# A change to a kernel

A Trainium2 kernel in raw Bass. Each change is traced through the code before it is run; then its result is given, and at the end why.

## The inputs

From the reference program:

~~~python
D_MODEL = 1024
BATCH = 1
SEQ = 1024
DEPTH = 1
HEAD_DIM = 64
CONV_WIDTH = D_MODEL // 2
CONV_K = 3
N_Q_HEADS = (D_MODEL // 2) // HEAD_DIM
N_KV_HEADS = 2
Q_PER_KV = N_Q_HEADS // N_KV_HEADS
ATTN_WIDTH = N_Q_HEADS * HEAD_DIM
KV_WIDTH = N_KV_HEADS * HEAD_DIM
MIX_WIDTH = CONV_WIDTH + ATTN_WIDTH
IN_WIDTH = 3 * CONV_WIDTH + ATTN_WIDTH + 2 * KV_WIDTH
WINDOW = 128
BLOCK = 128
N_BUCKETS = 32
MAX_DISTANCE = 128
N_EXPERTS = 32
TOP_K = 4
D_FF = D_MODEL
SWIGLU_LIMIT = 7.0
SWIGLU_ALPHA = 1.702
MOE_BLOCK = 128
EPS = 1e-5
kernel_name = "hymba_conv_swa_sink_t5_moe_block"
_drawn_inputs = setup_inputs
def setup_inputs(seed: int = 0) -> dict:
    key = jax.random.key(seed)
    ks = jax.random.split(key, 20)
    f32 = jnp.float32
    nrm = lambda k, shape, s: jax.random.normal(k, shape, f32) * s
    return {
        "x": nrm(ks[0], (BATCH, SEQ, D_MODEL), 1.0),
        "norm_mix": 1.0 + nrm(ks[1], (DEPTH, D_MODEL), 0.02),
        "w_in": nrm(ks[2], (DEPTH, D_MODEL, IN_WIDTH), D_MODEL ** -0.5),
        "b_in": nrm(ks[3], (DEPTH, IN_WIDTH), 0.02),
        "conv_w": nrm(ks[4], (DEPTH, CONV_K, CONV_WIDTH), CONV_K ** -0.5),
        "q_norm": 1.0 + nrm(ks[5], (DEPTH, HEAD_DIM), 0.02),
        "k_norm": 1.0 + nrm(ks[6], (DEPTH, HEAD_DIM), 0.02),
        "sinks": nrm(ks[7], (DEPTH, N_Q_HEADS), 1.0),
        "rel_bias": nrm(ks[8], (N_BUCKETS, N_Q_HEADS), 0.1),
        "out_norm_conv": 1.0 + nrm(ks[9], (DEPTH, CONV_WIDTH), 0.02),
        "out_norm_attn": 1.0 + nrm(ks[10], (DEPTH, ATTN_WIDTH), 0.02),
        "w_out": nrm(ks[11], (DEPTH, MIX_WIDTH, D_MODEL), MIX_WIDTH ** -0.5),
        "b_out": nrm(ks[12], (DEPTH, D_MODEL), 0.02),
        "norm_ffn": 1.0 + nrm(ks[13], (DEPTH, D_MODEL), 0.02),
        "w_router": nrm(ks[14], (DEPTH, D_MODEL, N_EXPERTS), D_MODEL ** -0.5),
        "b_router": nrm(ks[15], (DEPTH, N_EXPERTS), 0.01),
        "w1": nrm(ks[16], (DEPTH, N_EXPERTS, D_MODEL, 2 * D_FF), D_MODEL ** -0.5),
        "b1": nrm(ks[17], (DEPTH, N_EXPERTS, 2 * D_FF), 0.02),
        "w2": nrm(ks[18], (DEPTH, N_EXPERTS, D_FF, D_MODEL), D_FF ** -0.5),
        "b2": nrm(ks[19], (DEPTH, N_EXPERTS, D_MODEL), 0.02),
    }
def setup_inputs(seed=0):
    import zlib
    import numpy as np
    out = dict(_drawn_inputs(seed))
    spreads = {}
    factors = {'sinks': 5.325, 'b1': 6.852, 'b2': 7.921}
    for name, (base, spread) in spreads.items():
        noise = np.random.default_rng([zlib.crc32(name.encode()), seed]).standard_normal(out[name].shape)
        drawn = base * np.exp(spread * noise) if base else spread * noise
        out[name] = __import__('jax').numpy.asarray(drawn.astype(out[name].dtype))
    for name, factor in factors.items():
        out[name] = (out[name] * factor).astype(out[name].dtype)
    return out
~~~

## The kernel

This version passes the check below. Parts that the changes do not touch are left out, as marked.

~~~python
from contextlib import ExitStack
import numpy as np
import concourse.bass as bass
from concourse import mybir
ALU = mybir.AluOpType
ACT = mybir.ActivationFunctionType
F32 = mybir.dt.float32
BF16 = mybir.dt.bfloat16
I32 = mybir.dt.int32
U32 = mybir.dt.uint32
AX_X = mybir.AxisListType.X
P = 128
D = 1024
S = 1024
NB = S // P
KD = D // P
CW = 512
CC = CW // P
HD = 64
NH = 8
HALF = NH // 2
NKV = 2
AW = NH * HD
KVW = NKV * HD
# ... lines 25 to 28 left out
NE = 32
# ... lines 30 to 40 left out
PW = 256
# ... lines 42 to 46 left out
C_ID, C_TRI, C_IOTA, C_ONES, C_E, C_PART, C_TOK, C_HOT = 0, 128, 256, 512, 640, 672, 673, 721
# ... lines 48 to 74 left out
    def __init__(self, sem, unit=1, credit=0):
        self.sem, self.unit, self.credit = sem, unit, credit
# ... lines 77 to 79 left out
class Steps:
    def __init__(self, sem, per):
        self.sem, self.per, self.n = sem, per, 0
    def did(self, ins):
        ins.then_inc(self.sem, 1)
        self.n += 1
    def value(self, t):
        return t * self.per + self.n
# ... lines 88 to 91 left out
def head_of(s):
    return HALF * (s // HALF) + 2 * (s % 2) + s % HALF // 2
def mixer(nc, x_rows, out_rows, h2_rows, rel_rows, norm_mix, w_in, b_in, conv_w, q_norm, k_norm, sinks,
          rel_bias, out_norm_conv, out_norm_attn, w_out, b_out, norm_ffn, w_router, b_router, const,
          cst, tri_b, ones_b, picked, gates, before):
    ident = cst[:, C_ID:C_ID + P]
    with ExitStack() as ctx:
        def sb(name, shape, dt=F32):
            return ctx.enter_context(nc.sbuf_tensor(name, shape, dt))
        def ps(name, shape):
            return ctx.enter_context(nc.psum_tensor(name, shape, F32))
        all_sems = []
        def sem(name):
            all_sems.append(ctx.enter_context(nc.semaphore(name)))
            return all_sems[-1]
        credited = []
        def event(name, unit=1, credit=0):
            e = Event(sem(name), unit, credit)
            if credit:
                credited.append(e)
            return e
        w_in_sb = sb("w_in_sb", [P, KD, IN_W])
        w_out_sb = sb("w_out_sb", [P, KD, D])
        w_router_sb = sb("w_router_sb", [P, KD, NE])
        norm_ffn_row = sb("norm_ffn_row", [P, D])
# ... lines 117 to 121 left out
        attn_g_col = vectors[:, 36:40]
        q_norm_col = vectors[:, 40:41]
        k_norm_col = vectors[:, 41:42]
        b_qkv_row = sb("b_qkv_row", [P, AW + 2 * KVW])
        b_out_row = sb("b_out_row", [P, D])
        b_router_row = sb("b_router_row", [P, NE])
        q_scale_col = sb("q_scale_col", [P, 1])
        sink_row = sb("sink_row", [P, NH])
        rel_bias_sb = sb("rel_bias_sb", [NBUCKET, NH])
# ... lines 131 to 141 stand in the diff
        qk_sq = sb("qk_sq", [P, AW + KVW])
        qn = sb("qn", [P, AW])
        kn = sb("kn", [P, NKV, 2, HD])
        qT = sb("qT", [P, NH // 2, P])
        kT = sb("kT", [P, NKV, 2, P])
        v_keys = sb("v_keys", [P, 2, KVW])
        conv_u = sb("conv_u", [P, 2, P])
        conv_x = sb("conv_x", [P, CC, P + 2])
        conv_t = sb("conv_t", [P, 3, P])
        conv_y = sb("conv_y", [P, CC, P])
# ... lines 152 to 164 stand in the diff
        best_i = sb("best_i", [P, 8], U32)
        hot = sb("hot", [P, TOP_K, NE])
        hot_g = sb("hot_g", [P, TOP_K, NE])
        used = [0]
# ... lines 169 to 171 left out
        ss_x, ms_x, rstd_x = cols(1), cols(1), cols(1)
        ss_qk, ms_qk, rstd_qk = cols(NH + NKV), cols(NH + NKV), cols(NH + NKV)
        top, neg_top, sink_gap, sink_exp = cols(NH), cols(NH), cols(NH), cols(NH)
        row_sum, denom, rdenom = cols(NH), cols(NH), cols(NH)
        ss_ca, ms_ca, rstd_ca = cols(2), cols(2), cols(2)
        ss_f, ms_f, rstd_f = cols(1), cols(1), cols(1)
# ... lines 178 to 181 left out
        conv_ss = sb("conv_ss", [P, P])
        ps_q = ps("ps_q", [P, 512])
        ps_kv = ps("ps_kv", [P, 512])
        ps_c = ps("ps_c", [P, 2, 512])
        ps_s = ps("ps_s", [P, 2048])
# ... lines 187 to 192 stand in the diff
        qkv_w_loaded = [sem(f"qkv_w_loaded{i}") for i in range(2)]
        conv_w_loaded = [sem(f"conv_w_loaded{c}") for c in range(CC)]
        out_w_loaded = sem("out_w_loaded")
        cleared = sem("buffers_cleared")
# ... lines 197 to 207 left out
        x_squared = event("x_squared")
# ... lines 209 to 216 left out
        v_ready = event("v_ready")
# ... lines 218 to 222 left out
        conv_done = [event(f"conv_done{c}") for c in range(CC)]
        u_ready = [event(f"u_ready{c}") for c in range(CC)]
        conv_out = [event(f"conv_out{c}", 1, 1) for c in range(CC)]
        conv_squared = event("conv_squared")
        conv_scaled = event("conv_scaled")
        conv_summed = event("conv_summed")
        qk_turned = event("qk_turned")
        k_shifted = event("k_shifted")
        qT_ready = event("qT_ready")
        scored = [event(f"scored_{i}") for i in ("first", "second")]
# ... lines 233 to 246 stand in the diff
        res_loaded = event("res_loaded", 16)
        res_biased = event("res_biased")
        conv_mixed = event("conv_mixed")
        attn_mixed = event("attn_mixed")
        x1_ready = event("x1_ready", 1, 1)
        x1_squared = event("x1_squared")
# ... lines 253 to 258 left out
        parts_read = event("parts_read")
        conv_joined = event("conv_joined")
        routed = event("routed")
        logits_read = event("logits_read", 1, 1)
# ... lines 263 to 269 stand in the diff
        ctx.callback(clear_sems, nc, all_sems)
        block = ctx.enter_context(nc.Block())
        early = [
            (rel_const, const[:, C_HOT:C_W]),
            (rel_bias_sb[:], rel_bias),
            (sink_row[:], sinks[0].partition_broadcast(P)),
            (cst[:], const[:, 0:C_HOT]),
            (vector_rows[0:8, :], norm_mix.rearrange("o (k p) -> (o k) p", p=P)),
# ... lines 278 to 284 stand in the diff
            (vector_rows[41:42, HD:P], k_norm),
        ]
        late = [
# ... lines 288 to 293 left out
        def wait(eng, e, t):
            eng.wait_ge(e.sem, e.of(t))
        @block.sync
        def _(sp):
            w_rows = w_in[0].rearrange("(k p) n -> p k n", p=P)
            sp.dma_start(x_in[:], x_rows[0:P, :]).then_inc(x_loaded.sem, 16)
            for dst, src in early:
                sp.dma_start(dst, src).then_inc(early_loaded, 16)
            for i in range(2):
                part = slice(i * KD // 2, (i + 1) * KD // 2)
                sp.dma_start(w_in_sb[:, part, QKV0:IN_W], w_rows[:, part, QKV0:IN_W]).then_inc(qkv_w_loaded[i], 16)
            sp.dma_start(b_qkv_row[:], b_in[0, QKV0:IN_W].partition_broadcast(P)).then_inc(qkv_b_loaded, 16)
            sp.wait_ge(rel_made, 1)
            sp.dma_start(rel_rows, rel_row).then_inc(rel_stored, 16)
            def load_conv_w(c):
                for j in range(3):
                    first = j * CW + c * P
                    sp.dma_start(w_in_sb[:, :, first:first + P], w_rows[:, :, first:first + P]).then_inc(conv_w_loaded[c], 16)
            load_conv_w(0)
            sp.wait_ge(rel_stored, 16)
            slanted = bass.AP(tensor=rel_rows.tensor, offset=0, ap=[[1, P], [REL_W, NH], [1, 2 * P]])
            sp.dma_start(probs[:], slanted).then_inc(bias_loaded, 16)
            for c in range(1, CC):
# ... lines 317 to 323 stand in the diff
            def load_residual(t):
                wait(sp, x1_ready, t - 1)
                sp.dma_start(x_res[:], x_rows[bass.ds(t * P, P), :]).then_inc(res_loaded.sem, 16)
            with sp.Fori(0, NB - 1) as t:
# ... lines 328 to 331 left out
        def _(pool):
# ... lines 333 to 336 left out
            nc.gpsimd.memset(v_keys[:], 0.0).then_inc(cleared, 1)
# ... lines 338 to 341 left out
            def rsqrt(mean, t, src, dst, done):
                wait(pool, mean, t)
                nc.gpsimd.tensor_tensor(dst, src, minus_half[:, 0:src.shape[1]], ALU.pow).then_inc(done.sem, 1)
# ... lines 345 to 348 left out
            def add_taps_pool(t, c):
# ... lines 350 to 354 left out
                pool.wait_ge(pstep.sem, pstep.value(t))
                pstep.did(nc.gpsimd.tensor_tensor(conv_t[:, 1, :], conv_t[:, 2, :], conv_t[:, 1, :], ALU.add))
                pool.wait_ge(pstep.sem, pstep.value(t))
                nc.gpsimd.tensor_tensor(conv_t[:, 2, :], conv_t[:, 1, :], conv_t[:, 0, :], ALU.add).then_inc(tapped[c].sem, 1)
            def one_block(t, more, first=False):
# ... lines 360 to 362 left out
                if first:
                    wait(pool, biased[1], t)
                    nc.gpsimd.tensor_tensor(bias_all[:, :, 0:P], bias_prev[:],
                                            cst[:, C_ONES:C_ONES + P].unsqueeze(1).broadcast_to([P, NH, P]),
                                            ALU.mult).then_inc(bias_switched, 1)
                add_taps_pool(t, 3)
                for i in range(CC):
                    wait(pool, conv_out[i], t)
                wait(pool, conv_mixed, t - 1)
                nc.gpsimd.tensor_tensor(conv_s[:], conv_y[:], conv_g_col.unsqueeze(2).broadcast_to([P, CC, P]),
# ... lines 373 to 384 left out
                one_block(t, True)
            one_block(NB - 1, False)
        @block.scalar
# ... lines 388 to 394 stand in the diff
                wait(act, qk_ready, n)
                nc.scalar.activation(qk_sq[:], qk[:], ACT.Square).then_inc(qk_squared.sem, 1)
            def add_u_bias(t, c):
                wait(act, conv_done[c], t)
                if c < 2:
                    wait(act, conv_out[c + 2], t - 1)
                else:
# ... lines 402 to 407 stand in the diff
            square_qk(0)
            act.wait_ge(scale_made, 1)
# ... lines 410 to 416 stand in the diff
                nc.scalar.activation(kT[:, :, 1, :], ps_s[:, 512:512 + 2 * P].rearrange("p (v k) -> p v k", v=2),
# ... lines 418 to 439 stand in the diff
                for i in range(2):
                    wait(act, h2_turned[i], t)
                    nc.scalar.copy(h2T[:, 4 * i:4 * i + 4, :], ps_s[:, 512 * i:512 * i + 512].rearrange(
                        "p (k q) -> p k q", k=4)).then_inc(h2T_ready[i].sem, 1)
                wait(act, parts_routed, t)
                nc.scalar.copy(route_parts[:], ps_parts).then_inc(parts_read.sem, 1)
# ... lines 446 to 448 left out
                nc.scalar.activation(exp4, best[:, 0:TOP_K], ACT.Exp, bias=neg_best,
                                     accum_out=sum4).then_inc(best_exped.sem, 1)
# ... lines 451 to 455 left out
        def _(dve):
            def mean(ss, ms, width):
                return nc.vector.tensor_scalar(ms, ss, 1.0 / width, EPS, ALU.mult, ALU.add)
            def x_to_mean(n):
                wait(dve, x_squared, n)
                mean(ss_x, ms_x, D).then_inc(x_mean.sem, 1)
            def read_hT(n, i):
                wait(dve, x_turned[i], n)
                nc.vector.tensor_tensor(hT[:, 4 * i:4 * i + 4, :],
                                        ps_c[:, i, :].rearrange("p (k q) -> p k q", k=4),
                                        norm_mix_col[:, 4 * i:4 * i + 4].unsqueeze(2).broadcast_to([P, 4, P]),
                                        ALU.mult).then_inc(hT_ready[i].sem, 1)
            def read_qkv(n):
# ... lines 469 to 473 left out
                nc.vector.tensor_copy(v_keys[:, 0, :], v_keys[:, 1, :]).then_inc(v_shifted.sem, 1)
                wait(dve, v_shifted, n)
                nc.vector.tensor_tensor(v_keys[:, 1, :], ps_kv[:, KVW:2 * KVW], b_qkv_row[:, AW + KVW:],
                                        ALU.add).then_inc(v_ready.sem, 1)
            def norm_qk(n):
# ... lines 479 to 482 left out
                mean(ss_qk, ms_qk, HD).then_inc(qk_mean.sem, 1)
# ... lines 484 to 492 left out
            def gate_input(t, c):
                wait(dve, conv_done[c], t)
                wait(dve, u_ready[c], t)
                nc.vector.scalar_tensor_tensor(out=conv_x[:, c, 2:], in0=ps_c[:, c % 2, P:2 * P],
                                               scalar=b_in_col[:, CC + c:CC + c + 1], in1=conv_u[:, c % 2, :],
                                               op0=ALU.add, op1=ALU.mult).then_inc(gated[c].sem, 1)
            def add_taps(t, c):
                wait(dve, gated[c], t)
                then_wait(t, nc.vector.tensor_scalar(conv_t[:, 0, :], conv_x[:, c, 2:], conv_w_col[:, 2, c:c + 1],
                                                     None, ALU.mult))
                then_wait(t, nc.vector.scalar_tensor_tensor(
                    out=conv_t[:, 1, :], in0=conv_x[:, c, 1:P + 1], scalar=conv_w_col[:, 1, c:c + 1],
                    in1=conv_t[:, 0, :], op0=ALU.mult, op1=ALU.add))
                nc.vector.scalar_tensor_tensor(
                    out=conv_t[:, 2, :], in0=conv_x[:, c, 0:P], scalar=conv_w_col[:, 0, c:c + 1],
                    in1=conv_t[:, 1, :], op0=ALU.mult, op1=ALU.add).then_inc(tapped[c].sem, 1)
            def gate_output(t, c):
                wait(dve, tapped[c], t)
                nc.vector.scalar_tensor_tensor(out=conv_y[:, c, :], in0=ps_c[:, c % 2, 0:P], scalar=b_in_col[:, c:c + 1],
                                               in1=conv_t[:, 2, :], op0=ALU.add, op1=ALU.mult).then_inc(conv_out[c].sem, 1)
            def then_wait(t, ins):
                vstep.did(ins)
                dve.wait_ge(vstep.sem, vstep.value(t))
            def add_bias(t, i):
                part = slice(i * HALF, (i + 1) * HALF)
                nc.vector.tensor_tensor(probs[:, part, :], ps_heads[:, part, :], bias_all[:, part, :],
                                        ALU.add).then_inc(biased[i].sem, 1)
            def find_top(t, i):
                part = slice(i * HALF, (i + 1) * HALF)
                then_wait(t, nc.vector.tensor_tensor(top[:, part], denom[:, part], sink_slots[:, part], ALU.max))
# ... lines 523 to 528 stand in the diff
            nc.vector.tensor_copy(sink_slots[:].rearrange("p (g b a) -> p g b a", g=2, b=2),
                                  sink_row[:].rearrange("p (g a b) -> p g b a", g=2, b=2)).then_inc(slots_made, 1)
            nc.vector.tensor_copy(rel_bias_slots[:].rearrange("p (g b a) -> p g b a", g=2, b=2),
                                  rel_bias_sb[:].rearrange("p (g a b) -> p g b a", g=2, b=2)).then_inc(slots_made, 1)
            dve.wait_ge(rel_summed, 1)
            nc.vector.tensor_tensor(rel_row, ps_s[0:NH, 0:REL_W], rel_const[0:NH, REL_W:2 * REL_W],
                                    ALU.add).then_inc(rel_made, 1)
            dve.wait_ge(vectors_turned, 1)
            nc.vector.tensor_copy(vectors[:], ps_s[:, 512:554]).then_inc(vectors_ready, 1)
# ... lines 538 to 544 left out
            nc.vector.tensor_copy(bias_prev[:], ps_heads[:, :, 0:P]).then_inc(bias_flipped, 1)
            nc.vector.tensor_copy(bias_all[:, :, P:2 * P], ps_heads[:, :, P:2 * P]).then_inc(bias_flipped, 1)
            dve.wait_ge(bias_flipped, 2)
            nc.vector.tensor_copy(tri_b[:], cst[:, C_TRI:C_TRI + P])
            nc.vector.tensor_copy(ones_b[:], cst[:, C_ONES:C_ONES + P])
# ... lines 550 to 605 stand in the diff
                wait(dve, conv_mixed, t)
# ... lines 607 to 612 stand in the diff
                wait(dve, attn_mixed, t)
                nc.vector.scalar_tensor_tensor(out=x1[:], in0=ps_s[:, D:2 * D], scalar=rstd_ca[:, 1:2],
                                               in1=x1[:], op0=ALU.mult, op1=ALU.add).then_inc(x1_ready.sem, 1)
                if more:
                    read_hT(t + 1, 1)
                wait(dve, x1_squared, t)
                mean(ss_f, ms_f, D).then_inc(f_mean.sem, 1)
                wait(dve, f_rstd, t)
                nc.vector.scalar_tensor_tensor(out=h2[:], in0=x1[:], scalar=rstd_f, in1=norm_ffn_row[:],
# ... lines 622 to 633 left out
                then_wait(t, nc.vector.tensor_tensor(
                    hot[:], cst[:, C_E:C_E + NE].unsqueeze(1).broadcast_to([P, TOP_K, NE]),
                    best_f[:, 0:TOP_K].unsqueeze(2).broadcast_to([P, TOP_K, NE]), ALU.is_equal))
                then_wait(t, nc.vector.tensor_reduce(picked[:, bass.ds(t, 1), :].rearrange("p o e -> p (o e)"),
                                                     hot[:].rearrange("p k e -> p e k"), AX_X, ALU.max))
# ... lines 639 to 642 left out
                then_wait(t, nc.vector.reciprocal(rsum4, sum4))
                then_wait(t, nc.vector.tensor_scalar(gate4, exp4, rsum4, None, ALU.mult))
                then_wait(t, nc.vector.tensor_tensor(hot_g[:], hot[:], gate4.unsqueeze(2).broadcast_to([P, TOP_K, NE]),
# ... lines 646 to 654 left out
        def _(pe):
# ... lines 656 to 659 left out
            def project_q(n):
                for k in range(KD):
# ... lines 662 to 664 left out
                    pe.matmul(ps_q[:], hT[:, k, :], w_in_sb[:, k, QKV0:QKV0 + AW], start=(k == 0), stop=(k == KD - 1))
            def project_kv(n, ks=range(KD)):
                for k in ks:
                    last = pe.matmul(ps_kv[:, 0:2 * KVW], hT[:, k, :], w_in_sb[:, k, QKV0 + AW:IN_W],
# ... lines 669 to 671 left out
            def route_quarters(t):
                for r in range(2):
                    wait(pe, h2T_ready[r], t)
                    for g in range(4):
                        k = 4 * r + g
                        last = pe.matmul(ps_parts[g * NE:(g + 1) * NE, :], w_router_sb[:, k, :], h2T[:, k, :],
                                         start=(r == 0), stop=(r == 1), tile_position=(0, g * NE))
                last.then_inc(parts_routed.sem, 1)
            def project_conv(t, c, parts=range(3)):
                pe.wait_ge(conv_w_loaded[c], 48)
                for j in parts:
                    for k in range(KD):
                        first = j * CW + c * P
                        last = pe.matmul(ps_c[:, c % 2, j * P:(j + 1) * P], w_in_sb[:, k, first:first + P],
# ... lines 686 to 706 stand in the diff
                      start=True, stop=True).then_inc(rel_summed, 1)
            pe.transpose(ps_s[:, 512:554], vector_rows, ident[0:42, 0:42]).then_inc(vectors_turned, 1)
            wait(pe, x_normed, 0)
# ... lines 710 to 715 left out
            for i in range(4):
                last = pe.matmul(ps_s[:, i * 512:(i + 1) * 512], rel_const[:, 2 * REL_W:], probs[:, 2 * i:2 * i + 2, :].rearrange(
                    "p h k -> p (h k)"), start=True, stop=True)
# ... lines 719 to 725 stand in the diff
                    pe.transpose(ps_s[:, i * P:(i + 1) * P], qn[:, i * P:(i + 1) * P], ident)
                for i in range(NKV):
# ... lines 728 to 735 stand in the diff
                    h = head_of(s)
                    a = HD * (h % 2)
                    last = pe.matmul(ps_heads[:, s, :], qT[a:a + HD, h // 2, :],
                                     kT[a:a + HD, h // (NH // NKV), :, :].rearrange("p j k -> p (j k)"),
# ... lines 740 to 781 stand in the diff
                    project_q(t + 1)
                wait(pe, h2_ready, t)
                for i in range(2):
                    for k in range(4 * i, 4 * i + 4):
                        last = pe.transpose(ps_s[:, k * P:(k + 1) * P], h2[:, k * P:(k + 1) * P], ident)
# ... lines 787 to 794 left out
                last = pe.matmul(ps_route, route_parts[:], cst[:, C_STACK:C_STACK + NE], start=True, stop=True)
# ... lines 796 to 799 left out
def experts(nc, h2_rows, out_rows, w1, b1, w2, b2, cst, tri_b, ones_b, picked, gates, before):
    ident = cst[:, C_ID:C_ID + P]
    ones = cst[:, C_ONES:C_ONES + P]
# ... lines 803 to 806 left out
    with ExitStack() as ctx:
        def sb(name, shape, dt=F32):
            return ctx.enter_context(nc.sbuf_tensor(name, shape, dt))
        def ps(name, shape):
            return ctx.enter_context(nc.psum_tensor(name, shape, F32))
        def sem(name):
            return ctx.enter_context(nc.semaphore(name))
        credited = []
        def event(name, unit=1, credit=0):
            e = Event(sem(name), unit, credit)
            if credit:
                credited.append(e)
            return e
        def wait(eng, e, t):
            eng.wait_ge(e.sem, e.of(t))
# ... lines 822 to 867 left out
        earlier = sb("earlier", [P, P])
        order = sb("order", [P, P], BF16)
        ends = sb("ends", [1, len(SIZES)], I32)
        ended, started, first, held, size, past = (sb(n, [P, 1]) for n in ("ended", "started", "first", "held", "size", "past"))
# ... lines 872 to 889 left out
        rstep = Steps(sem("routing_step"), 0)
# ... lines 891 to 955 left out
        def _(sp):
            def load_pieces(i, e):
                w, first = (w1, 2 * i * PW) if 2 * i < P1 else (w2, (2 * i - P1) * PW)
                src = w[0, e, :, first:first + 2 * PW].rearrange("o (k p) f -> p (o k) f", p=P)
                sp.dma_start(w_slot[:, i, :, :], src).then_inc(w_loaded[i].sem, 16)
            sp.wait_ge(pool_moved.sem, 32)
            sp.wait_ge(rows_moved.sem, 16)
            wide, narrow_jobs = job_counts(sp)
            with sp.If(wide > 0):
                with sp.Fori(0, wide) as q:
                    e = expert_of(sp, q)
                    for i in range(LOADS):
                        wait(sp, w_used[i], q - 1)
                        load_pieces(i, bass.ds(e, 1))
            with sp.If(narrow_jobs > 0):
                with sp.Fori(0, narrow_jobs) as t:
                    q = t + wide
                    e = expert_of(sp, q)
                    for i in range(LOADS):
                        wait(sp, w_used[i], q - 1)
                        load_pieces(i, bass.ds(e, 1))
                        if i == W1_LOADS - 1:
                            wait(sp, hid_read[W1_LOADS - 1], t - 1)
                            src = b1[0, bass.ds(e, 1), :].rearrange("o f -> (o f)")
                            sp.dma_start(b1_row[:], src.partition_broadcast(P)).then_inc(b1_loaded.sem, 16)
                    wait(sp, out_read[1], t - 1)
                    src = b2[0, bass.ds(e, 1), :].rearrange("o f -> (o f)")
                    sp.dma_start(b2_row[:], src.partition_broadcast(P)).then_inc(b2_loaded.sem, 16)
        @block.gpsimd
        def _(pool):
            pool.dma_start(y_rows[0:NE, 0, :], b1[0, :, 0:D]).then_inc(pool_moved.sem, 16)
            pool.dma_start(y_rows[0:NE, 1, :], b1[0, :, D:2 * D]).then_inc(rows_moved.sem, 16)
# ... lines 988 to 1006 left out
            def get(done, i, n):
                nc.gpsimd.indirect_dma_start(
                    out=x_got[0:n, i, :], out_offset=None, in_=h2_rows,
                    in_offset=bass.IndirectOffsetOnAxis(ap=idx_next[0:n, i:i + 1], axis=0)).then_inc(done.sem, 16)
# ... lines 1011 to 1052 left out
        def _(act):
            nc.scalar.copy(iota_b[:], cst[:, C_IOTA:C_IOTA + CAP]).then_inc(counters_copied, 1)
            nc.scalar.copy(entry[:, :, 0], cst[:, C_TOK:C_TOK + NB]).then_inc(counters_copied, 1)
            nc.scalar.copy(entry[:, :, 1], cst[:, C_TOK + NB:C_TOK + 2 * NB]).then_inc(counters_copied, 1)
            for bank in ps_flat:
                nc.scalar.activation(bank, cst[:, 0:2 * CAP], ACT.Copy, scale=0.0).then_inc(units_cleared, 1)
            act.wait_ge(biases_read, 3)
            def wide_job(q):
                e = expert_of(act, q)
                wait(act, unit_read[PIECES - 1], q - 1)
                nc.scalar.copy(b2_cur[:], b2T[:, :, bass.ds(e, 1)].rearrange("p m o -> p (m o)")).then_inc(b2_ready.sem, 1)
# ... lines 1064 to 1068 left out
                for p in range(P1, PIECES):
                    wait(act, unit_done[p], q)
                    for u in range(2):
                        m = 2 * (p - P1) + u
                        last = nc.scalar.activation(yT[:, m, :], ps_unit[p % RING][:, u, :], ACT.Identity,
                                                    bias=b2_cur[:, m:m + 1])
# ... lines 1075 to 1092 left out
        def _(dve):
            v = nc.vector
            def then_wait(ins):
                rstep.did(ins)
                dve.wait_ge(rstep.sem, rstep.n)
# ... lines 1098 to 1105 left out
            def read_list(t):
# ... lines 1107 to 1112 left out
                v.tensor_reduce(gate_next[:], list_sb[:, :, 2:5], AX_X, ALU.add).then_inc(gate_summed.sem, 1)
            then_wait(v.scalar_tensor_tensor(out=token[:], in0=cst[:, C_TOK:C_TOK + NB], scalar=32.0,
# ... lines 1115 to 1123 left out
            then_wait(v.tensor_scalar(limits[:, 0, :], cst[:, C_IOTA:C_IOTA + last_size], float(SIZE_STEP), float(SIZES[0]),
                                      ALU.mult, ALU.add))
            then_wait(v.tensor_scalar(marks[:], cst[:, C_IOTA:C_IOTA + len(SIZES)], float(P),
# ... lines 1127 to 1140 left out
            then_wait(v.tensor_scalar(first[:], started[:], job, -float(CAP), ALU.subtract, ALU.mult))
            then_wait(v.scalar_tensor_tensor(out=junk_e[:, 2, :], in0=cst[:, C_E:C_E + NE], scalar=ended[:], in1=counts[:],
                                             op0=ALU.is_equal, op1=ALU.mult, accum_out=held[:]))
            then_wait(v.tensor_scalar(past[:], ended[:], NE - 0.5, 4096.0, ALU.is_gt, ALU.mult))
            then_wait(v.scalar_tensor_tensor(out=limits[:, 1, :], in0=limits[:, 0, :], scalar=first[:],
                                             in1=held[:].broadcast_to([P, last_size]), op0=ALU.add, op1=ALU.is_lt,
                                             accum_out=size[:]))
# ... lines 1148 to 1153 left out
            v.tensor_copy(fields[:, 2:3], first[:]).then_inc(fields_cast, 1)
            then_wait(v.tensor_tensor(other[:], counts[:].unsqueeze(1).broadcast_to([P, NB, NE]), rank[:], ALU.subtract))
            then_wait(v.tensor_tensor(other[:], other[:], token[:].unsqueeze(2).broadcast_to([P, NB, NE]), ALU.add))
# ... lines 1157 to 1162 left out
            v.tensor_scalar(order[:], cst[:, C_IOTA:C_IOTA + P], order_rank[:], None, ALU.is_equal).then_inc(order_ready, 1)
# ... lines 1164 to 1203 left out
            turned = ps_flat[0].rearrange("p (j u e) -> p j u e", u=2, e=NE)
            b1_units = b1T[:].rearrange("p (j u) e -> p j u e", u=2)
            v.tensor_copy(b1_units[:, :, 0, :], turned[:, :, 0, :]).then_inc(biases_read, 1)
            v.tensor_scalar(b1_units[:, :, 1, :], turned[:, :, 1, :], 1.0, None, ALU.add).then_inc(biases_read, 1)
# ... lines 1208 to 1244 left out
            def read_narrow_list(t):
# ... lines 1246 to 1250 left out
                v.tensor_reduce(gate_next[:, 0:1], list_sb[:, 0, 2:5], AX_X, ALU.add).then_inc(gate_summed.sem, 1)
# ... lines 1252 to 1313 left out
        def _(pe):
# ... lines 1315 to 1330 left out
            def piece(q, p, n):
# ... lines 1332 to 1335 left out
                first = p % 2 * PW
# ... lines 1337 to 1401 left out
            def biases():
                pe.wait_ge(pool_moved.sem, 32)
                pe.wait_ge(rows_moved.sem, 16)
                for m in range(2 * P1):
                    first = (m // 2) * PW + m % 2
# ... lines 1407 to 1443 left out
def program(nc, x, norm_mix, w_in, b_in, conv_w, q_norm, k_norm, sinks, rel_bias, out_norm_conv,
# ... lines 1445 to 1449 left out
    with ExitStack() as ctx:
        cst = ctx.enter_context(nc.sbuf_tensor("cst", [P, C_HOT], F32))
# ... lines 1452 to 1455 left out
        before = ctx.enter_context(nc.sbuf_tensor("before", [P, NB + 1, NE], BF16))
# ... lines 1457 to 1480 left out
~~~

## The check

Each version is built for the chip and then run in the instruction-level simulator with its race detector on. The run must end, and the outputs must be finite and agree with the reference within bounds. A version can fail by a data race, a semaphore race, a deadlock, NaN or inf, wrong values, a read of memory that it has not written, or a refusal by the build. The simulator fills memory that was never written with NaN and refuses most reads of bytes that still belong to an earlier tile.

## Change 1, to the kernel above

~~~diff
--- before.py
+++ after.py
@@ -131,11 +131,9 @@
         rel_bias_slots = sb("rel_bias_slots", [NBUCKET, NH])
         sink_slots = sb("sink_slots", [P, NH])
         minus_half = sb("minus_half", [P, NH + NKV])
-        bias_prev = sb("bias_prev", [P, NH, P])
         bias_all = sb("bias_all", [P, NH, 2 * P])
         x_in = sb("x_in", [P, D])
         x_res = sb("x_res", [P, D])
-        junk = sb("junk", [P, D])
         xn = sb("xn", [P, D])
         hT = sb("hT", [P, KD, P])
         qk = sb("qk", [P, AW + KVW])
@@ -152,13 +150,16 @@
         conv_sq = sb("conv_sq", [P, CC, P])
         conv_s = sb("conv_s", [P, CC, P])
         probs = sb("probs", [P, NH, 2 * P])
-        pT = sb("pT", [P, 2, 2 * P])
-        attn = sb("attn", [P, AW])
+        pT = sb("pT", [P, 2, 2, HALF * P])
+        diag = sb("diag", [P, NH, P])
+        attn_ss = sb("attn_ss", [P, P])
         attnT = sb("attnT", [P, CC, P])
         x1 = sb("x1", [P, D])
         h2 = sb("h2", [P, D])
         h2T = sb("h2T", [P, KD, P])
         small = sb("small", [P, 160])
+        bias_prev = h2[:].rearrange("p (h q) -> p h q", h=NH)
+        attn_sq = qk_sq[:, 0:AW].rearrange("p (c q) -> p c q", c=CC)
         rel_const = x1[:, 0:2 * REL_W + P]
         vector_rows = h2[0:42, 0:P]
         rel_row = h2T[:].rearrange("p k q -> p (k q)")[0:NH, 0:REL_W]
@@ -187,6 +188,7 @@
         ps_heads = ps_s[:].rearrange("p (h k) -> p h k", h=NH)
         ps_route = ps_s[:, 1024:1024 + NE]
         ps_parts = ps_s[:, 1536:1536 + P]
+        ps_turned = [[ps_q[:], ps_kv[:]], [ps_s[:, 1024:1536], ps_s[:, 1536:2048]]]
         early_loaded = sem("early_loaded")
         late_loaded = sem("late_loaded")
         qkv_b_loaded = sem("qkv_b_loaded")
@@ -233,14 +235,14 @@
         biased = [event(f"biased_{i}") for i in ("first", "second")]
         bias_switched = sem("bias_switched")
         neg_ready = [event(f"neg_ready_{i}") for i in ("first", "second")]
-        exped = [event(f"exped{h}") for h in range(NH)]
-        sink_exped = event("sink_exped")
-        p_turned = [event(f"p_turned{h}") for h in range(NH)]
-        pT_ready = [event(f"pT_ready{h}") for h in range(NH)]
-        av_done = [event(f"av_done{h}", 1, 1) for h in range(NH)]
-        attn_ready = event("attn_ready")
+        exped = [event(f"exped_{i}") for i in ("first", "second")]
+        diag_ready = [event(f"diag_ready_{i}") for i in ("first", "second")]
+        p_turned = [[event(f"p_turned_{i}{j}") for j in range(2)] for i in ("first", "second")]
+        pT_ready = [[event(f"pT_ready_{i}{j}") for j in range(2)] for i in ("first", "second")]
+        av_done = event("av_done")
         attn_squared = event("attn_squared")
-        attn_turned = event("attn_turned")
+        attn_joined = event("attn_joined")
+        attn_summed = event("attn_summed")
         attnT_ready = event("attnT_ready")
         ca_mean = event("conv_attn_mean")
         ca_rstd = event("conv_attn_rstd")
@@ -263,7 +265,7 @@
         stored = event("rows_stored", 32, 1)
         best_ready = event("best_ready")
         best_exped = event("best_exped")
-        vstep = Steps(sem("vector_step"), 21)
+        vstep = Steps(sem("vector_step"), 23)
         pstep = Steps(sem("pool_step"), 8)
         gated = [event(f"gated{c}") for c in range(CC)]
         tapped = [event(f"tapped{c}") for c in range(CC)]
@@ -278,7 +280,8 @@
             (vector_rows[8:20, :], b_in[:, 0:QKV0].rearrange("o (k p) -> (o k) p", p=P)),
             (vector_rows[20:32, :], conv_w.rearrange("o j (c p) -> (o j c) p", p=P)),
             (vector_rows[32:36, :], out_norm_conv.rearrange("o (k p) -> (o k) p", p=P)),
-            (vector_rows[36:40, :], out_norm_attn.rearrange("o (k p) -> (o k) p", p=P)),
+            (vector_rows[36:40, 0:HD], out_norm_attn[:, 0:AW // 2].rearrange("o (h d) -> (o h) d", d=HD)),
+            (vector_rows[36:40, HD:P], out_norm_attn[:, AW // 2:AW].rearrange("o (h d) -> (o h) d", d=HD)),
             (vector_rows[40:41, 0:HD], q_norm),
             (vector_rows[40:41, HD:P], q_norm),
             (vector_rows[41:42, 0:HD], k_norm),
@@ -317,7 +320,11 @@
                 load_conv_w(c)
             for dst, src in late:
                 sp.dma_start(dst, src).then_inc(late_loaded, 16)
-            sp.dma_start(w_out_sb[:], w_out[0].rearrange("(k p) n -> p k n", p=P)).then_inc(out_w_loaded, 16)
+            sp.dma_start(w_out_sb[:, 0:CC, :], w_out[0, 0:CW, :].rearrange("(k p) n -> p k n", p=P)).then_inc(out_w_loaded, 16)
+            for i in range(2):
+                first = CW + i * AW // 2
+                sp.dma_start(w_out_sb[i * HD:(i + 1) * HD, CC:, :],
+                             w_out[0, first:first + AW // 2, :].rearrange("(h d) n -> d h n", d=HD)).then_inc(out_w_loaded, 16)
             def load_block(n, rows):
                 wait(sp, x_normed, n)
                 sp.dma_start(x_in[:], rows).then_inc(x_loaded.sem, 16)
@@ -388,7 +395,7 @@
         def _(act):
             def prepare(n):
                 wait(act, x_loaded, n)
-                nc.scalar.activation(junk[:], x_in[:], ACT.Square, accum_out=ss_x).then_inc(x_squared.sem, 1)
+                nc.scalar.activation(xn[:], x_in[:], ACT.Square, accum_out=ss_x).then_inc(x_squared.sem, 1)
                 wait(act, x_rstd, n)
                 nc.scalar.activation(xn[:], x_in[:], ACT.Copy, scale=rstd_x).then_inc(x_normed.sem, 1)
             def square_qk(n):
@@ -402,6 +409,17 @@
                     wait(act, conv_out[c - 2], t)
                 nc.scalar.activation(conv_u[:, c % 2, :], ps_c[:, c % 2, 2 * P:3 * P], ACT.Identity,
                                      bias=b_in_col[:, 2 * CC + c:2 * CC + c + 1]).then_inc(u_ready[c].sem, 1)
+            def exp_half(t, i):
+                wait(act, neg_ready[i], t)
+                for h in range(HALF):
+                    s = HALF * i + h
+                    nc.scalar.activation(probs[:, s, :], probs[:, s, :], ACT.Exp, bias=neg_top[:, s:s + 1],
+                                         accum_out=row_sum[:, s:s + 1])
+                part = slice(i * HALF, (i + 1) * HALF)
+                nc.scalar.activation(sink_exp[:, part], sink_gap[:, part], ACT.Exp).then_inc(exped[i].sem, 1)
+            def turn_read_act(t, i):
+                wait(act, p_turned[i][1], t)
+                nc.scalar.copy(pT[:, i, 1, :], ps_turned[i][1]).then_inc(pT_ready[i][1].sem, 1)
             prepare(0)
             act.wait_ge(vectors_ready, 1)
             nc.scalar.activation(q_scale_col[:], q_norm_col, ACT.Copy, scale=HD ** -0.5).then_inc(scale_made, 1)
@@ -410,7 +428,6 @@
             act.wait_ge(cleared, 6)
             def one_block(t, more):
                 add_u_bias(t, 0)
-                add_u_bias(t, 1)
                 wait(act, qk_turned, t)
                 nc.scalar.copy(kT[:, :, 0, :], kT[:, :, 1, :]).then_inc(k_shifted.sem, 1)
                 wait(act, k_shifted, t)
@@ -418,22 +435,22 @@
                                      ACT.Copy, scale=k_norm_col)
                 nc.scalar.activation(qT[:].rearrange("p h q -> p (h q)"), ps_s[:, 0:512],
                                      ACT.Copy, scale=q_scale_col[:]).then_inc(qT_ready.sem, 1)
+                add_u_bias(t, 1)
+                exp_half(t, 0)
                 add_u_bias(t, 2)
-                for s in range(NH):
-                    if s % HALF == 0:
-                        wait(act, neg_ready[s // HALF], t)
-                    nc.scalar.activation(probs[:, s, :], probs[:, s, :], ACT.Exp, bias=neg_top[:, s:s + 1],
-                                         accum_out=row_sum[:, s:s + 1]).then_inc(exped[s].sem, 1)
+                exp_half(t, 1)
                 add_u_bias(t, 3)
-                nc.scalar.activation(sink_exp, sink_gap, ACT.Exp).then_inc(sink_exped.sem, 1)
+                turn_read_act(t, 0)
+                turn_read_act(t, 1)
                 wait(act, conv_out[3], t)
                 nc.scalar.activation(conv_sq[:], conv_y[:], ACT.Square).then_inc(conv_squared.sem, 1)
                 if more:
                     prepare(t + 1)
-                wait(act, attn_ready, t)
-                nc.scalar.activation(junk[:, 0:AW], attn[:], ACT.Square, accum_out=ss_ca[:, 1:2]).then_inc(attn_squared.sem, 1)
+                wait(act, av_done, t)
+                nc.scalar.activation(qk_sq[:, 0:AW], ps_c[:, 0, :],
+                                     ACT.Square).then_inc(attn_squared.sem, 1)
                 wait(act, x1_ready, t)
-                nc.scalar.activation(junk[:], x1[:], ACT.Square, accum_out=ss_f).then_inc(x1_squared.sem, 1)
+                nc.scalar.activation(h2[:], x1[:], ACT.Square, accum_out=ss_f).then_inc(x1_squared.sem, 1)
                 act.dma_start(out_rows[bass.ds(t * P, P), :], x1[:]).then_inc(stored.sem, 16)
                 wait(act, h2_ready, t)
                 act.dma_start(h2_rows[bass.ds(t * P, P), :], h2[:]).then_inc(stored.sem, 16)
@@ -523,6 +540,17 @@
                 nc.vector.tensor_tensor(sink_gap[:, part], sink_slots[:, part], top[:, part], ALU.subtract)
                 nc.vector.tensor_scalar(neg_top[:, part], top[:, part], -1.0, None,
                                         ALU.mult).then_inc(neg_ready[i].sem, 1)
+            def normalise(t, i):
+                part = slice(i * HALF, (i + 1) * HALF)
+                wait(dve, exped[i], t)
+                then_wait(t, nc.vector.tensor_tensor(denom[:, part], row_sum[:, part], sink_exp[:, part], ALU.add))
+                then_wait(t, nc.vector.reciprocal(rdenom[:, part], denom[:, part]))
+                nc.vector.tensor_tensor(diag[:, part, :], ident.unsqueeze(1).broadcast_to([P, HALF, P]),
+                                        rdenom[:, part].unsqueeze(2).broadcast_to([P, HALF, P]),
+                                        ALU.mult).then_inc(diag_ready[i].sem, 1)
+            def read_turned(t, i, j):
+                wait(dve, p_turned[i][j], t)
+                nc.vector.tensor_copy(pT[:, i, j, :], ps_turned[i][j]).then_inc(pT_ready[i][j].sem, 1)
             dve.wait_ge(cleared, 6)
             x_to_mean(0)
             dve.wait_ge(early_loaded, all_early)
@@ -550,56 +578,48 @@
             def one_block(t, more, first=False):
                 vstep.n = 0
                 then_wait(t, nc.vector.tensor_copy(conv_x[:, :, 0:2], conv_x[:, :, P:P + 2]))
-                for c in range(2):
-                    gate_input(t, c)
-                    add_taps(t, c)
-                    gate_output(t, c)
-                gate_input(t, 2)
+                gate_input(t, 0)
+                add_taps(t, 0)
+                gate_output(t, 0)
+                gate_input(t, 1)
                 wait(dve, scored[0], t)
                 if not first:
                     dve.wait_ge(bias_switched, 1)
-                wait(dve, av_done[NH - 1], t - 1)
                 add_bias(t, 0)
                 wait(dve, biased[0], t)
                 then_wait(t, nc.vector.tensor_reduce(denom[:, 0:HALF], probs[:, 0:HALF, :], AX_X, ALU.max))
                 wait(dve, scored[1], t)
                 add_bias(t, 1)
                 find_top(t, 0)
+                add_taps(t, 1)
+                gate_output(t, 1)
                 wait(dve, biased[1], t)
                 then_wait(t, nc.vector.tensor_reduce(denom[:, HALF:NH], probs[:, HALF:NH, :], AX_X, ALU.max))
                 find_top(t, 1)
+                normalise(t, 0)
+                gate_input(t, 2)
+                normalise(t, 1)
                 gate_output(t, 2)
-                for s in range(NH):
-                    wait(dve, p_turned[s], t)
-                    if s >= 2:
-                        wait(dve, av_done[s - 2], t)
-                    nc.vector.tensor_copy(pT[:, s % 2, :], (ps_q, ps_kv)[s % 2][:, 0:2 * P]).then_inc(pT_ready[s].sem, 1)
-                    if s == 2:
-                        gate_input(t, 3)
-                    elif s == 6:
-                        gate_output(t, 3)
-                wait(dve, sink_exped, t)
-                then_wait(t, nc.vector.tensor_tensor(denom, row_sum, sink_exp, ALU.add))
-                then_wait(t, nc.vector.reciprocal(rdenom.rearrange("p (g a b) -> p g b a", g=2, b=2),
-                                                   denom.rearrange("p (g b a) -> p g b a", g=2, b=2)))
+                gate_input(t, 3)
+                read_turned(t, 0, 0)
+                read_turned(t, 1, 0)
+                gate_output(t, 3)
                 if more:
                     x_to_mean(t + 1)
                 wait(dve, conv_squared, t)
                 nc.vector.tensor_reduce(conv_ss[:], conv_sq[:].rearrange("p c q -> p q c"), AX_X,
                                         ALU.add).then_inc(conv_joined.sem, 1)
-                wait(dve, av_done[NH - 1], t)
-                nc.vector.tensor_tensor(attn[:].rearrange("p (h d) -> p h d", d=HD),
-                                        ps_c[:, 0, :].rearrange("p (h d) -> p h d", d=HD),
-                                        rdenom.unsqueeze(2).broadcast_to([P, NH, HD]), ALU.mult).then_inc(attn_ready.sem, 1)
+                wait(dve, av_done, t)
+                nc.vector.tensor_tensor(attnT[:].rearrange("p (a b) q -> p a b q", b=2),
+                                        ps_c[:, 0, :].rearrange("p (a b q) -> p a b q", b=2, q=P),
+                                        attn_g_col.rearrange("p (b a) -> p a b", a=2).unsqueeze(3).broadcast_to([P, 2, 2, P]),
+                                        ALU.mult).then_inc(attnT_ready.sem, 1)
+                wait(dve, attn_squared, t)
+                nc.vector.tensor_reduce(attn_ss[:], attn_sq.rearrange("p c q -> p q c"), AX_X,
+                                        ALU.add).then_inc(attn_joined.sem, 1)
+                wait(dve, attn_summed, t)
                 wait(dve, conv_summed, t)
-                nc.vector.tensor_copy(ss_ca[:, 0:1], ps_kv[:, 2 * P:2 * P + 1]).then_inc(vstep.sem, 1)
-                vstep.n += 1
-                wait(dve, attn_turned, t)
-                nc.vector.tensor_tensor(attnT[:], ps_c[:, 1, :].rearrange("p (c q) -> p c q", c=CC),
-                                        attn_g_col.unsqueeze(2).broadcast_to([P, CC, P]),
-                                        ALU.mult).then_inc(attnT_ready.sem, 1)
-                dve.wait_ge(vstep.sem, vstep.value(t))
-                wait(dve, attn_squared, t)
+                then_wait(t, nc.vector.tensor_copy(ss_ca, ps_kv[:, 2 * P:2 * P + 2]))
                 mean(ss_ca, ms_ca, CW).then_inc(ca_mean.sem, 1)
                 if more:
                     read_hT(t + 1, 0)
@@ -607,6 +627,8 @@
                 wait(dve, ca_rstd, t)
                 wait(dve, res_biased, t)
                 wait(dve, stored, t - 1)
+                if first:
+                    dve.wait_ge(bias_switched, 1)
                 dve.wait_ge(late_loaded, all_late)
                 then_wait(t, nc.vector.scalar_tensor_tensor(out=x1[:], in0=ps_s[:, 0:D], scalar=rstd_ca[:, 0:1],
                                                             in1=x_res[:], op0=ALU.mult, op1=ALU.add))
@@ -686,21 +708,28 @@
                                          hT[:, k, :], start=(k == 0), stop=(k == KD - 1))
                 if parts[-1] == 2:
                     last.then_inc(conv_done[c].sem, 1)
-            def turn_p(t, s):
-                wait(pe, exped[s], t)
-                if s >= 2:
-                    wait(pe, pT_ready[s - 2], t)
+            def turn_p(t, i):
+                wait(pe, diag_ready[i], t)
                 for j in range(2):
-                    last = pe.transpose((ps_q, ps_kv)[s % 2][:, j * P:(j + 1) * P], probs[:, s, j * P:(j + 1) * P], ident)
-                last.then_inc(p_turned[s].sem, 1)
-            def attend(t, s):
-                h = head_of(s)
-                kv = h // (NH // NKV)
-                wait(pe, pT_ready[s], t)
+                    for h in range(HALF):
+                        s = HALF * i + h
+                        last = pe.matmul(ps_turned[i][j][:, h * P:(h + 1) * P], probs[:, s, j * P:(j + 1) * P], diag[:, s, :],
+                                         start=True, stop=True)
+                    last.then_inc(p_turned[i][j].sem, 1)
+            def attend(t):
+                wait(pe, v_ready, t)
+                wait(pe, conv_out[2], t)
                 for j in range(2):
-                    last = pe.matmul(ps_c[:, 0, h * HD:(h + 1) * HD], pT[:, s % 2, j * P:(j + 1) * P],
-                                     v_keys[:, j, kv * HD:(kv + 1) * HD], start=(j == 0), stop=(j == 1))
-                last.then_inc(av_done[s].sem, 1)
+                    for i in range(2):
+                        wait(pe, pT_ready[i][j], t)
+                    for i in range(2):
+                        last = pe.matmul(ps_c[i * HD:(i + 1) * HD, 0, :], v_keys[:, j, i * HD:(i + 1) * HD], pT[:, i, j, :],
+                                         start=(j == 0), stop=(j == 1), tile_position=(0, i * HD))
+                last.then_inc(av_done.sem, 1)
+            def sum_squares(t, joined, ss, i, done):
+                wait(pe, joined, t)
+                pe.matmul(ps_kv[:, 2 * P + i:2 * P + i + 1], ss[:], cst[:, C_ONES:C_ONES + 1],
+                          start=True, stop=True).then_inc(done.sem, 1)
             pe.wait_ge(early_loaded, all_early)
             pe.wait_ge(slots_made, 2)
             pe.matmul(ps_s[0:NH, 0:REL_W], rel_bias_slots[:], rel_const[0:NBUCKET, 0:REL_W],
@@ -719,7 +748,7 @@
             last.then_inc(bias_turned, 1)
             def one_block(t, more):
                 project_conv(t, 0)
-                project_conv(t, 1)
+                project_conv(t, 1, (0,))
                 wait(pe, qk_normed, t)
                 pe.wait_ge(bias_flipped, 2)
                 for i in range(NH // 2):
@@ -728,8 +757,7 @@
                     last = pe.transpose(ps_s[:, 512 + i * P:512 + (i + 1) * P],
                                         kn[:, i, :, :].rearrange("p j d -> p (j d)"), ident)
                 last.then_inc(qk_turned.sem, 1)
-                wait(pe, conv_out[0], t)
-                project_conv(t, 2)
+                project_conv(t, 1, (1, 2))
                 wait(pe, qT_ready, t)
                 wait(pe, logits_read, t - 1)
                 for s in (0, 2, 1, 3, 4, 6, 5, 7):
@@ -740,42 +768,33 @@
                                      start=True, stop=True)
                     if s % HALF == HALF - 1:
                         last.then_inc(scored[s // HALF].sem, 1)
+                wait(pe, conv_out[0], t)
+                project_conv(t, 2)
                 wait(pe, conv_out[1], t)
-                project_conv(t, 3, (0, 1))
-                turn_p(t, 0)
-                project_conv(t, 3, (2,))
-                for s in range(NH):
-                    if s + 1 < NH:
-                        turn_p(t, s + 1)
-                    if s == 0:
-                        wait(pe, conv_out[2], t)
-                        wait(pe, v_ready, t)
-                    attend(t, s)
+                project_conv(t, 3)
+                for i in range(2):
+                    turn_p(t, i)
+                attend(t)
                 wait(pe, conv_scaled, t)
                 wait(pe, biased[1], t)
-                pe.wait_ge(out_w_loaded, 16)
+                pe.wait_ge(out_w_loaded, 48)
                 for n in range(2):
                     for k in range(CC):
                         last = pe.matmul(ps_s[:, n * 512:(n + 1) * 512], conv_s[:, k, :],
                                          w_out_sb[:, k, n * 512:(n + 1) * 512], start=(k == 0), stop=(k == CC - 1))
                     if n == 0:
-                        wait(pe, conv_joined, t)
-                        pe.matmul(ps_kv[:, 2 * P:2 * P + 1], conv_ss[:], cst[:, C_ONES:C_ONES + 1],
-                                  start=True, stop=True).then_inc(conv_summed.sem, 1)
-                        wait(pe, attn_ready, t)
-                        wait(pe, conv_out[3], t)
-                        for c in range(CC):
-                            turned = pe.transpose(ps_c[:, 1, c * P:(c + 1) * P], attn[:, c * P:(c + 1) * P], ident)
-                        turned.then_inc(attn_turned.sem, 1)
+                        sum_squares(t, conv_joined, conv_ss, 0, conv_summed)
                 last.then_inc(conv_mixed.sem, 1)
+                sum_squares(t, attn_joined, attn_ss, 1, attn_summed)
+                wait(pe, attnT_ready, t)
                 if more:
                     wait(pe, x_normed, t + 1)
+                    wait(pe, conv_out[3], t)
                     turn_x(t + 1, 0)
-                wait(pe, attnT_ready, t)
                 for n in range(2):
                     for k in range(CC):
                         last = pe.matmul(ps_s[:, D + n * 512:D + (n + 1) * 512], attnT[:, k, :],
-                                         w_out_sb[:, CC + k, n * 512:(n + 1) * 512], start=(k == 0), stop=(k == CC - 1))
+                                         w_out_sb[:, CC + head_of(k), n * 512:(n + 1) * 512], start=(k == 0), stop=(k == CC - 1))
                 last.then_inc(attn_mixed.sem, 1)
                 if more:
                     turn_x(t + 1, 1)
~~~

### Trace

1. Hunks in order.
- SBUF: `bias_prev`, `junk` and `attn` are dropped. `pT` becomes [P,2,2,512]; `diag` [P,8,128] and `attn_ss` are new.
- `bias_prev` now aliases `h2`; `attn_sq` aliases `qk_sq[:, 0:512]`.
- `ps_turned` = ps_q, ps_kv, ps_s banks 2 and 3.
- Events are regrouped per half; `vstep` per block goes 21 → 23.
- `early` gains one DMA, with `out_norm_attn` split by halves.
- `w_out_sb` loads in three DMAs.
- ACT squares go into `xn`, `qk_sq`, `h2`; `exp_half` and `turn_read_act` are new; `add_u_bias(t, 1)` moves.
- DVE: `normalise`, `read_turned`, a reordered block, and the `av_done` wait of t-1 removed.
- PE: `turn_p` against `diag`, a column-tiled `attend`, `sum_squares`, `head_of(k)` in the output projection.

2. `vstep` count. Does a block make 23 increments? Removed: two `then_wait` (denom, reciprocal) and the manual `vstep.n += 1`, three in all. Added: two `normalise` calls of two each, plus the `ss_ca` copy, five in all. `add_taps` still runs for c = 0, 1. 21 − 3 + 5 = 23. `out_w_loaded` is 3 × 16 = 48, matching the wait. The definition of `all_early` is left out.

3. Space. Removed 4 + 4 + 2 KiB and the old `pT` of 2 KiB; added 8 + 4 + 0.5 KiB. Net growth is 512 bytes per partition; the total cannot be formed.

4. Layout. `head_of` gives 0,2,1,3 for s = 0..3. `turn_p` computes probsᵀ·diag(rdenom), so `pT[:, i, j]` holds [key, (h, q)] in slot order; `rdenom` is now written and read in slot order. `attend` puts kv head i on partitions 64i..64i+63, columns (h, q). Chunk c of `attnT` at partition (i, d) is head 4i + head_of(c). `w_out_sb[i*64+d, 4+h]` is row 512 + 256i + 64h + d, read at `CC + head_of(k)`: head 4i + head_of(k). Gain: `attn_g_col` column h is local head h; "p (b a) -> p a b" gives column 2b + a to chunk 2a + b; chunk 1 gets column 2, chunk 2 gets column 1, equal to `head_of`. The indices agree.

5. PSUM groups in `attend`. Two groups are open in ps_c bank 0, on quadrants 0–1 and 2–3. The Trainium skill, "PSUM — Partial Sum Buffer", states that `first_mm` clears only the quadrants written, so j = 0, i = 1 leaves the first group's bits set. Tile columns 0 and 64 match the output start partitions. `turn_p` matmuls each carry `start=True, stop=True` and accumulate nothing.

6. `turn_p` reads `probs` after `diag_ready[i]`, which follows `exped[i]`, attached to the last activation of `exp_half` on ACT's FIFO queue. Does `turn_p(t,1)` overwrite scores in banks 2, 3 before `add_bias(t,1)` reads them? `diag_ready[1]` comes after `wait(dve, biased[1], t)`. Does `turn_p(t,0)` overwrite ps_q and ps_kv early? `read_qkv(t)` precedes block t on DVE, and `diag_ready[0]` follows several DVE waits inside the block. Both close.

7. `denom` reuse. `normalise(t,0)` writes `denom[:,0:4]` after `find_top(t,0)` read it under `then_wait`; `find_top(t,1)` uses columns 4:8. Removed `av_done[NH-1]` wait: `add_bias(t)` writes `probs`, last read by `turn_p(t-1)`; DVE passed `wait(dve, av_done, t-1)` in the earlier block, and matmuls complete in order. `diag` and `pT` close the same way; ACT also waits on `av_done`.

8. `sum_squares` writes ps_kv columns 256, 257, now inside `ps_turned[0][1]`. ACT's copy of it increments `pT_ready[0][1]`, which `attend` waits on earlier in PE order. DVE reads both columns after `attn_summed` and `conv_summed`. The attention output projection writes banks 2, 3 after `attend` waited on `pT_ready[1][0]` and `pT_ready[1][1]`. Ordered.

9. Deadlock, block 0. PE scores need `qT_ready`; ACT gives it after `add_u_bias(0,0)` (needs `conv_done[0]`) and `qk_turned`. `conv_done[1]` arrives before the scores; `u_ready[1]` after `qT_ready`. DVE `gate_input(1)`, then `scored[0]`. PE conv 2 needs `conv_out[0]`, already given; conv 3 needs `conv_out[1]`, given before `normalise`. ACT `exp_half(0)`, `add_u_bias(2)`, `exp_half(1)`, `add_u_bias(3)`: each need is produced earlier in its producer's order. `gate_output(2)` needs pool taps after `gated[2]`. `attend` needs `conv_out[2]` and four copies. No cycle appears; blocks 3 and 7 repeat the pattern.

10. `conv_t` sharing. `add_taps(t,1)` and `gate_output(t,1)` precede `gate_input(t,2)`, which releases pool. `gate_input(t,3)` follows `gate_output(t,2)` on DVE. The head of `add_taps_pool` is left out.

11. Aliases. `bias_prev` in `h2`: written after the `vector_rows` transpose was copied (`vectors_turned`). ACT overwrites `h2` after `x1_ready(0)`, which follows the new `dve.wait_ge(bias_switched, 1)`. For t ≥ 1, `wait(dve, stored, t - 1)` covers the `h2` store. `xn` square in `prepare(t+1)`: `turn_x(t)` precedes `conv_done(t)`, which ACT waited on; the second write follows `x_rstd`. `qk_sq`: the read in `norm_qk(t)` precedes `qk_turned(t)`; `square_qk(t+1)` waits on `qk_ready`, raised on DVE after the `attn_ss` reduce.

12. The attention result in ps_c bank 0. ACT:
`wait(act, av_done, t)` then `activation(qk_sq[:, 0:AW], ps_c[:, 0, :], ACT.Square)`.
DVE:
`wait(dve, av_done, t)` then `tensor_tensor(attnT, ps_c[:, 0, :], ...)`.
Both read all 128 partitions × 512 fp32, the whole bank, and both are released by one increment. Does anything order the two reads? `wait(dve, attn_squared, t)` stands after the DVE read, not before it. ACT never waits on `attnT_ready`. In block 0 `av_done` reaches 1; ACT has done `prepare(1)`, DVE has done the `conv_ss` reduce, neither depends on the other's read. The old code squared the SBUF tile `attn` after `attn_ready`, so only DVE read the attention result in the bank. The same PSUM page states that ScalarE and VectorE on one bank × quadrant collide, a read against a read included, with wrong data or status 1004. The pair is unordered in every block, 0 to 7.

13. A second place: `turn_x(t + 1, 0)` follows `wait(pe, attnT_ready, t)` and `sum_squares` on `attn_joined`, which follows `attn_squared`, so both readers finish before PE rewrites bank 0. The body of `turn_x` is left out.

14. Weighing. Counts, layout and waits close. The one fault found is the unordered ACT and DVE reads of ps_c bank 0 after `av_done`, present on every schedule from block 0. It is a PSUM bank conflict; a detector blind to read-read pairs would let the version through. The forecast is a data race there.

Verdict before the run: it fails with a data race (chance of passing: 35 in 100).

### Result

The version failed with a data race.

~~~text
PsumBankConflict: PSUM bank conflict (core 0): Activation READ(ps_c) and the earlier DVE READ(ps_c) both use PSUM bank 2, partitions 0-31, and nothing orders them: the earlier instruction is DVE instruction #56 and engine Activation is only synchronized with DVE instructions through #54.
Prior Instruction I-512 : DVE TensorTensor wait:S[av_done]>=1 out=[dt.float32@attnT_set:[[512, 128], [1, 512]]] in=[dt.float32@ps_c_set:[[1024, 128], [1, 512]], dt.float32@vectors_set+36:[[42, 128], [1, 2], [2, 2], [0, 128]]] op=AluOpType.mult  update:S[attnT_ready]++1
Current Instruction I-325 : ACT Activation wait:S[av_done]>=R[Activation_tmp_279] out=[dt.float32@qk_sq_set:[[640, 128], [1, 512]]] in=[dt.float32@ps_c_set:[[1024, 128], [1, 512]], 0, 1, 0] func=ActivationFunctionType.Square  update:S[attn_squared]++1
~~~

## Trying a fix

Step 12 found this fault. I-512 is its DVE read producing `attnT` and I-325 its ACT square into `qk_sq`; both start on `S[av_done]`. The message's bank 2 is bank 0 of `ps_c`: DVE #56 is I-512, while Activation is synchronized only through #54.

~~~diff
--- before.py
+++ after.py
@@ -447,5 +447,5 @@
                 if more:
                     prepare(t + 1)
-                wait(act, av_done, t)
+                wait(act, attnT_ready, t)
                 nc.scalar.activation(qk_sq[:, 0:AW], ps_c[:, 0, :],
                                      ACT.Square).then_inc(attn_squared.sem, 1)
~~~

`attnT_ready` rises when the DVE read completes, and DVE waited on `av_done` first, so ACT is ordered after both PE and DVE. DVE waits on `attn_squared` only later, and everything it needs before `attnT_ready`, `x_squared` and `conv_squared` included, precedes the new wait on ACT, so no cycle forms. No count or space changes. Elsewhere the turned tiles give ACT and DVE separate banks. A hidden second fault in the aliases or left-out lines is the main risk. Chance of passing: 87 in 100.

The patched version passed the check.

The run confirms that ordering the two reads clears the check and that the check finds no second fault behind it; the patched version was not run on a chip. The patch cures the fault. It gives up the chance for ACT's square to run beside the DVE multiply, which could not share the bank safely. Moving DVE's `wait(dve, attn_squared, t)` before its read would be another place to mend, not tested here.

## Why change 1 failed

The Trainium skill, "PSUM — Partial Sum Buffer", forbids two engines in one bank × quadrant at once, a ScalarE read against a VectorE read included. Before the change ACT squared the SBUF tile `attn` after `attn_ready`, so it did not read that result in PSUM. A chip would be harmed wherever the reads overlap: that page reports `PSUM_COLLISION`, status 1004 and mostly wrong data.

The trace in hindsight. Step 12 decided it. Step 3, "Net growth is 512 bytes per partition", holds on recount: 4096 (`bias_prev`) + 4096 (`junk`) + 2048 (`attn`) + 2048 (old `pT`) = 12288 bytes removed, and 8192 + 4096 + 512 = 12800 added. The result settles the doubt of step 14: the detector does flag read-read pairs. Steps 2, 6, 10, 11 and 13 rested partly on left-out lines (`all_early`, `read_qkv`, `add_taps_pool`, `qk_ready`, `turn_x`); the patched version leaves them unchanged and passed.

To carry over. When a change gives one PSUM bank × quadrant a second reader on another engine, check that one read is ordered after the other's completion, by a direct wait or through a chain of waits; a shared wait on the producing matmul orders neither read against the other.
